# A change to a kernel

A Trainium2 kernel in raw Bass. Each change is traced through the code before it is run; then its result is given, and at the end why.

## The inputs

From the reference program:

~~~python
D_MODEL = 1024
BATCH = 1
SEQ = 1024
DEPTH = 2
CHUNK = 64
D_MIX = D_MODEL
M_HEADS = 4
M_HEAD_DIM = 128
M_WIDTH = M_HEADS * M_HEAD_DIM
CONV_K = 4
A_HEADS = 8
A_KV_HEADS = 2
A_HEAD_DIM = 64
A_WIDTH = A_HEADS * A_HEAD_DIM
A_KV_WIDTH = A_KV_HEADS * A_HEAD_DIM
WINDOW = 128
WIN_CHUNKS = WINDOW // CHUNK
ROPE_THETA = 10000.0
D_FF = 4 * D_MODEL
EPS = 1e-6
SPLIT_SIZES = (M_WIDTH, M_WIDTH, M_WIDTH, M_HEADS, M_HEADS, M_WIDTH, A_WIDTH, A_KV_WIDTH, A_KV_WIDTH)
P_IN = sum(SPLIT_SIZES)
kernel_name = 'hymba_mlstm_swa_block'
_drawn_inputs = setup_inputs
def setup_inputs(seed: int = 0) -> dict:
    key = jax.random.key(seed)
    ks = jax.random.split(key, 16)
    f32 = jnp.float32
    x = jax.random.normal(ks[0], (BATCH, SEQ, D_MODEL), f32)
    norm1_g = 1.0 + 0.02 * jax.random.normal(ks[1], (DEPTH, D_MODEL), f32)
    w_in = jax.random.normal(ks[2], (DEPTH, D_MODEL, P_IN), f32) * D_MODEL ** -0.5
    conv_w = jax.random.normal(ks[3], (DEPTH, CONV_K, 2 * M_WIDTH), f32) * CONV_K ** -0.5
    conv_b = 0.02 * jax.random.normal(ks[4], (DEPTH, 2 * M_WIDTH), f32)
    i_bias = 0.1 * jax.random.normal(ks[5], (DEPTH, M_HEADS), f32)
    f_bias = jnp.broadcast_to(jnp.linspace(3.0, 6.0, M_HEADS, dtype=f32), (DEPTH, M_HEADS)) + 0.1 * jax.random.normal(ks[6], (DEPTH, M_HEADS), f32)
    gate_b = jnp.concatenate([i_bias, f_bias], axis=-1)
    mlstm_norm_g = 1.0 + 0.02 * jax.random.normal(ks[7], (DEPTH, M_WIDTH), f32)
    q_norm_g = 1.0 + 0.02 * jax.random.normal(ks[8], (DEPTH, A_HEAD_DIM), f32)
    k_norm_g = 1.0 + 0.02 * jax.random.normal(ks[9], (DEPTH, A_HEAD_DIM), f32)
    sinks = 0.5 * jax.random.normal(ks[10], (DEPTH, A_HEADS), f32)
    w_out = jax.random.normal(ks[11], (DEPTH, D_MIX, D_MODEL), f32) * D_MIX ** -0.5
    norm2_g = 1.0 + 0.02 * jax.random.normal(ks[12], (DEPTH, D_MODEL), f32)
    w_ff1 = jax.random.normal(ks[13], (DEPTH, D_MODEL, D_FF), f32) * D_MODEL ** -0.5
    w_ff2 = jax.random.normal(ks[14], (DEPTH, D_FF, D_MODEL), f32) * D_FF ** -0.5
    return {'x': x, 'norm1_g': norm1_g, 'w_in': w_in, 'conv_w': conv_w, 'conv_b': conv_b,
            'gate_b': gate_b, 'mlstm_norm_g': mlstm_norm_g, 'q_norm_g': q_norm_g, 'k_norm_g': k_norm_g,
            'sinks': sinks, 'w_out': w_out, 'norm2_g': norm2_g, 'w_ff1': w_ff1, 'w_ff2': w_ff2}
def setup_inputs(seed=0):
    import zlib
    import numpy as np
    out = dict(_drawn_inputs(seed))
    spreads = {}
    factors = {'norm1_g': 3.334,
     'conv_b': 6.906,
     'mlstm_norm_g': 5.852,
     'q_norm_g': 8.0,
     'k_norm_g': 8.0,
     'sinks': 8.0}
    for name, (base, spread) in spreads.items():
        noise = np.random.default_rng([zlib.crc32(name.encode()), seed]).standard_normal(out[name].shape)
        drawn = base * np.exp(spread * noise) if base else spread * noise
        out[name] = __import__('jax').numpy.asarray(drawn.astype(out[name].dtype))
    for name, factor in factors.items():
        out[name] = (out[name] * factor).astype(out[name].dtype)
    return out
~~~

## The kernel

This version passes the check below. Parts that the changes do not touch are left out, as marked.

~~~python
import math
from contextlib import ExitStack
import concourse.bass as bass
from concourse import mybir
F32 = mybir.dt.float32
F32R = mybir.dt.float32r
BF16 = mybir.dt.bfloat16
ALU = mybir.AluOpType
ACT = mybir.ActivationFunctionType
AX = mybir.AxisListType
P = 128
D = 1024
S = 1024
DEPTH = 2
NT = S // P
KT = D // P
MH = 4
AH, KVH, DH = 8, 2, 64
TAPS = 4
FF = 4 * D
CH = FF // 256
EPS = 1e-6
UA, UB, UC, UF = 10, 12, 8, 4 * CH
U = UA + UB + UC + UF
GW = 258
ZG, ZA, ZV = 0, 8, 776
ZW = 5 * GW
ROWP = 64 + 64 + 8 + 8
PCOL = 8 * TAPS + 8 + 4
RING = 4
def trunk_kernel(nc, x, wtoken, wstream, rows, norm_g, cols, rope, consts, selector, out):
    LN_KAPPA = math.log(4.0 * math.sqrt(P))
    es = ExitStack()
    with es:
        def sem(name):
            return es.enter_context(nc.semaphore(name))
        start = (nc.sbuf_base + 63) // 64 * 64
        class Region:
            def __init__(self, at):
                self.at = at
            def __call__(self, name, shape, dt):
                size = 4 if dt != BF16 else 2
                for n in shape[1:]:
                    size *= n
                t = nc.alloc_sbuf_tensor_at(name, shape, dt, offset=self.at)
                self.at += (size + 31) // 32 * 32
                return t
# ... lines 48 to 52 left out
        wol = wide_w("wol", [P, KT, D], F32R)
        xs = Region(wide.at)("xs", [P, NT, D], F32)
        qk_r = Region(wide.at)
        qkT = qk_r("qkT", [P, NT, 2 * MH, P], F32)
# ... lines 57 to 131 left out
        fsc = tc("fsc", [P, MH], F32)
        ssc = tc("ssc", [P, MH], F32)
        sqj = tc("sqj", [P, MH, P], F32)
        assert tc.at <= nc.sbuf_usable_end, (tc.at, nc.sbuf_usable_end)
        tr_ = Region(hilo_at)
        pc = tr_("pc", [P, MH, P], F32)
        qe = tr_("qe", [P, MH, P], F32)
        wd = tr_("wd", [P, MH, P], F32)
        kTs = tr_("kTs", [P, MH, P], F32)
        kwn = tr_("kwn", [P, MH, P], F32)
        hn = tr_("hn", [P, MH, P], F32)
        mixf = tr_("mixf", [P, MH, P], F32)
        mxh = [tr_(f"mxh{b}", [P, KT, P], F32R) for b in range(2)]
        mxl = [tr_(f"mxl{b}", [P, KT, P], F32R) for b in range(2)]
        assert tr_.at <= ring_r.at
        tf = Region(tmp_at)
        Uh = tf("Uh", [P, 2, S], F32R)
        Ul = tf("Ul", [P, 2, S], F32R)
        rel = [tf(f"rel{b}", [P, 512], F32) for b in range(2)]
        ubf = [tf(f"ubf{b}", [P, 512], F32) for b in range(2)]
        tn = Region(max(ta.at, tf.at))
        ybuf = [tn(f"y{b}", [P, D], F32) for b in range(2)]
        junk = tn("junk", [P, D], F32)
        assert tn.at <= nc.sbuf_usable_end
        ps = es.enter_context(nc.psum_tensor("ps", [P, 8, 512], F32))
        G, SB, TB, OB = 0, 2, 4, 6
        zD = nc.dram_tensor("zD", [NT, P, ZW], F32, kind="Internal").ap()
        gD = nc.dram_tensor("gD", [MH, P, S], F32, kind="Internal").ap()
        aD = nc.dram_tensor("aD", [NT, P, 512], F32, kind="Internal").ap()
        x_t = x.rearrange("o (t p) d -> (o t) p d", p=P)
        out_t = out.rearrange("o (t p) d -> (o t) p d", p=P)
        s_pass = sem("s_pass")
        s_x = [sem(f"s_x{t}") for t in range(NT)]
        s_const = sem("s_const")
        s_par = sem("s_par")
        s_gain = sem("s_gain")
        s_raw = [sem(f"s_raw{s}") for s in range(RING)]
        w_hi, w_lo = sem("w_hi"), sem("w_lo")
        p_pe, p_act, p_dve, p_pool, p_sp = [sem(f"p_{n}") for n in ("pe", "act", "dve", "pool", "sp")]
        s_castb, s_half, s_mult = sem("s_castb"), sem("s_half"), sem("s_mult")
        n_ss, n_v, n_rs, n_y, n_tr, n_hi, n_lo = [sem(f"n_{n}") for n in ("ss", "v", "rs", "y", "tr", "hi", "lo")]
        s_spill = sem("s_spill")
        a_gN, a_abs, a_exp, a_ln, a_logf = [sem(f"a_{n}") for n in ("gN", "abs", "exp", "ln", "logf")]
        a_b, a_bN, a_aN, a_row, a_rz, a_del, a_scan = [sem(f"a_{n}") for n in ("b", "bN", "aN", "row", "rz", "del", "scan")]
        a_min, a_eM, a_eR, a_neg, a_mn, a_em, a_emN = [sem(f"a_{n}") for n in ("min", "eM", "eR", "neg", "mn", "em", "emN")]
        a_done, a_ev = sem("a_done"), sem("a_ev")
        a_out = [sem(f"a_out{b}") for b in range(4)]
        b_zq = [sem(f"b_zq{b}") for b in range(2)]
        b_gt = sem("b_gt")
        b_sq, b_ss, b_ms, b_rs, b_rc, b_rsn, b_add, b_rq = [sem(f"b_{n}") for n in ("sq", "ss", "ms", "rs", "rc", "rsn", "add", "rq")]
        b_v = [sem(f"b_v{b}") for b in range(2)]
        b_one = sem("b_one")
        b_qkt, b_qS, b_k, b_kp, b_sc, b_mx, b_nm, b_sk = [sem(f"b_{n}") for n in ("qkt", "qS", "k", "kp", "sc", "mx", "nm", "sk")]
        b_p, b_es, b_pt, b_pa, b_pd, b_pv, b_den, b_rd, b_ctx, b_ct, b_at = [
            sem(f"b_{n}") for n in ("p", "es", "pt", "pa", "pd", "pv", "den", "rd", "ctx", "ct", "at")]
        b_ao = [sem(f"b_ao{b}") for b in range(2)]
        b_go = [sem(f"b_go{b}") for b in range(2)]
        b_g, b_ev, b_c1, b_c2, b_c3, b_cv, b_th, b_si, b_gs, b_pad = [
            sem(f"b_{n}") for n in ("g", "ev", "c1", "c2", "c3", "cv", "th", "si", "gs", "pad")]
        c_in = [sem(f"c_in{b}") for b in range(2)]
        c_xt = [sem(f"c_xt{b}") for b in range(2)]
        c_one, c_z, c_wl = sem("c_one"), sem("c_z"), sem("c_wl")
        c_bc, c_st, c_kt, c_ks, c_p, c_qe, c_wd, c_kw, c_scl = [sem(f"c_{n}") for n in ("bc", "st", "kt", "ks", "p", "qe", "wd", "kw", "scl")]
        c_num, c_kv, c_up, c_dn, c_dm, c_dx, c_rr, c_r2, c_vv, c_sq, c_v2, c_rs, c_f, c_hn = [
            sem(f"c_{n}") for n in ("num", "kv", "up", "dn", "dm", "dx", "rr", "r2", "vv", "sq", "v2", "rs", "f", "hn")]
        c_ht, c_mix, c_mh, c_ml, c_op, c_x, c_ah, c_al = [sem(f"c_{n}") for n in ("ht", "mix", "mh", "ml", "op", "x", "ah", "al")]
        f_u, f_rel, f_uh, f_ub, f_ul, f_y, f_acc = [sem(f"f_{n}") for n in ("u", "rel", "uh", "ub", "ul", "y", "acc")]
        PHASES = 4
        def alone(eng):
            eng.sem_inc(s_pass, 1)
        def barrier(eng, own, others, n):
            alone(eng)
            eng.drain().then_inc(own, 1)
            for o in others:
                eng.wait_ge(o, n)
            alone(eng)
        block = es.enter_context(nc.Block())
        @block.sync
        def _(sp):
            sp.dma_start(ident[:], consts[0]).then_inc(s_const, 16)
            sp.dma_start(zst[0][:, 0:P], consts[2]).then_inc(s_const, 16)
            sp.dma_start(tri[:], consts[1]).then_inc(s_const, 16)
            sp.dma_start(sel[:], selector).then_inc(s_const, 16)
            def unit_a(l, n, slot):
                sp.wait_ge(w_lo, l * U + max(n + 1, RING))
                sp.dma_start(raw[slot][:], wtoken[l, n]).then_inc(s_raw[slot], 16)
            def unit(l, n, slot):
                sp.wait_ge(w_lo, l * U + (n + 1))
                sp.dma_start(raw[slot][:, 0:D], wstream[l, n - UA]).then_inc(s_raw[slot], 16)
            with sp.Fori(0, DEPTH) as l:
                unit_a(l, 0, 0)
                sp.dma_start(gB[:], norm_g[l, 0].partition_broadcast(P)).then_inc(s_gain, 16)
                unit_a(l, 1, 1)
                sp.dma_start(rowp[:], rows[l].partition_broadcast(P)).then_inc(s_par, 16)
                sp.dma_start(pcol[:], cols[l]).then_inc(s_par, 16)
                unit_a(l, 2, 2)
                unit_a(l, 3, 3)
                for n in range(RING, UA):
                    unit_a(l, n, n % RING)
                def load_qk(i, a):
                    sp.dma_start(zq[a][:], zD[i, :, ZA:ZA + 640]).then_inc(b_zq[a], 16)
                    sp.dma_start(ropeT[a][:], rope[i]).then_inc(b_zq[a], 16)
                for a in range(2):
                    sp.wait_ge(a_out[a], l * 160 + 6 * 16 + 1)
                    load_qk(a, a)
                for p in range(3):
                    unit(l, UA + p, (2 + p) % RING)
                sp.wait_ge(s_spill, (l + 1) * (16 * NT))
                barrier(sp, p_sp, (p_pe, p_act, p_dve, p_pool), l * PHASES + 1)
                def load_v(i, a, first):
                    sp.dma_start(v1[a][:, :, 0:DH], zD[i, :, ZA + 640:ZV].rearrange("p (g d) -> p g d", d=DH)).then_inc(b_v[a], 16)
                    sp.dma_start(v0[a][0:64, :, 0:DH], zD[i, 0:64, ZA + 640:ZV].rearrange("p (g d) -> p g d", d=DH)).then_inc(b_v[a], 16)
                    if not first:
                        sp.dma_start(v0[a][64:128, :, 0:DH], zD[i - 1, 64:128, ZA + 640:ZV].rearrange("p (g d) -> p g d", d=DH)
                                     ).then_inc(b_v[a], 16)
                def load_b(j, last):
                    if not last:
                        for a in range(2):
                            T = l * NT + j * 2 + a
                            sp.wait_ge(b_rc, T + (1 + 2))
                            alone(sp)
                            sp.wait_ge(b_rsn, T + 1)
                            alone(sp)
                            load_qk(j * 2 + (a + 2), a)
                        for k in range(3):
                            s = (2 + k) % RING
                            sp.wait_ge(w_lo, l * U + (j * 3 + k) + (UA + RING + 1))
                            sp.dma_start(raw[s][:, 0:D], wstream[l, j * 3 + (k + 3)]).then_inc(s_raw[s], 16)
                        for a in range(2):
                            sp.wait_ge(b_pv, l * NT + j * 2 + (a + 2))
                            alone(sp)
                            load_v(j * 2 + (a + 2), a, False)
                    else:
                        for k in range(RING):
                            unit(l, UA + UB + k, (1 + k) % RING)
                    for x in range(2):
                        sp.wait_ge(b_gs, (l * 4 + j) * 2 + (x + 1))
                        alone(sp)
                        sp.dma_start(gD[j, :, x * 512:(x + 1) * 512], acc[x][:]).then_inc(b_go[x], 16)
                for b in range(4):
                    sp.wait_ge(a_out[b], l * 160 + 161)
                load_v(0, 0, True)
                load_v(1, 1, False)
                with sp.Fori(0, MH - 1) as j:
                    load_b(j, False)
                load_b(MH - 1, True)
                barrier(sp, p_sp, (p_pe, p_act, p_dve, p_pool), l * PHASES + 2)
                def load_c(j, p, first):
                    i = j * 2 + p
                    if not first:
                        sp.wait_ge(c_kv, l * NT + (i - 1))
                        sp.wait_ge(c_mix, l * NT + (i - 1))
                        sp.wait_ge(c_al, l * NT + (i - 1))
                        alone(sp)
                    sp.dma_start(vaug[p][:, :, 0:P], zD[i, :, ZV:ZV + 512].rearrange("p (h d) -> p h d", h=MH)
                                 ).then_inc(c_in[p], 16)
                    sp.dma_start(att[p][:], aD[i].rearrange("p (h d) -> p h d", h=MH)).then_inc(c_in[p], 16)
                    if first and p == 0:
                        for b in range(2):
                            sp.wait_ge(b_go[b], (l + 1) * 64 + 1)
                    sp.dma_start(gst[p][:], gD[:, :, bass.ds(i * P, P)].rearrange("h p t -> p h t")
                                 ).then_inc(c_in[p], 16)
                    if not first:
                        sp.wait_ge(c_x, l * NT + i)
                        alone(sp)
                    sp.dma_start(xt[p][:], out_t[i]).then_inc(c_xt[p], 16)
                def unit_c(k):
                    if k < 6:
                        sp.wait_ge(w_lo, l * U + (UA + UB + k + 1))
                    else:
                        sp.wait_ge(c_wl, l * 4 + (k - 5))
                    sp.dma_start(raw[(1 + k) % RING][:, 0:D], wstream[l, UB + k]).then_inc(s_raw[(1 + k) % RING], 16)
                load_c(0, 0, True)
                unit_c(4); unit_c(5)
                load_c(0, 1, True)
                unit_c(6); unit_c(7)
                with sp.Fori(1, NT // 2) as j:
                    load_c(j, 0, False)
                    load_c(j, 1, False)
                sp.dma_start(gB[:], norm_g[l, 1].partition_broadcast(P)).then_inc(s_gain, 16)
                sp.wait_ge(w_lo, l * U + (UA + UB + RING + 4))
                alone(sp)
                sp.wait_ge(c_wl, l * 4 + 4)
                alone(sp)
                for k in range(RING):
                    sp.dma_start(raw[(1 + k) % RING][:, 0:D], wstream[l, UB + UC + k]).then_inc(s_raw[(1 + k) % RING], 16)
                barrier(sp, p_sp, (p_pe, p_act, p_dve, p_pool), l * PHASES + 3)
                with sp.Fori(1, CH) as c:
                    for k in range(RING):
                        sp.wait_ge(w_lo, l * U + (c * RING + k) + (UA + UB + UC + 1))
                        sp.dma_start(raw[(1 + k) % RING][:, 0:D], wstream[l, (c * RING + k) + (UB + UC)]
                                     ).then_inc(s_raw[(1 + k) % RING], 16)
                for t in range(NT):
                    sp.wait_ge(f_acc, l * (16 * CH) + ((CH - 1) * 16 + (2 * t + 2 + 4)))
                    sp.dma_start(out_t[t], xs[:, t, :]).then_inc(s_spill, 16)
                barrier(sp, p_sp, (p_pe, p_act, p_dve, p_pool), l * PHASES + 4)
            sp.wait_ge(s_spill, (DEPTH + 1) * (16 * NT))
        slotA = [3, 3, 2, 2]
        slotB = [MH, 0, MH, MH]
        slotC = [UC // RING] * RING
        slotF = [CH] * RING
        per_layer = [slotA[s] + slotB[s] + slotC[s] + slotF[s] for s in range(RING)]
        def landed(eng, l, slot, before, use):
            eng.wait_ge(s_raw[slot], (l * (16 * per_layer[slot]) + use * 16) + 16 * (before + 1))
        @block.scalar
        def _(act):
            def split_a(l, slot, before, use):
                landed(act, l, slot, before, use)
                nc.scalar.copy(whi[slot][:], raw[slot][:]).then_inc(w_hi, 1)
            def split_hi(l, slot, before, use, dst):
                landed(act, l, slot, before, use)
                nc.scalar.copy(dst, raw[slot][:, 0:D]).then_inc(w_hi, 1)
            def square(nb, t):
                act.wait_ge(s_x[t], 16)
                act.wait_ge(n_ss, nb * NT + (t + 1))
                nc.scalar.activation(junk[:], xs[:, t, :], ACT.Square, accum_out=ssA[:, t:t + 1]).then_inc(n_ss, 1)
            def norm_hi(nb, t):
                act.wait_ge(n_tr, nb * NT + (t + 1 + 2))
                bank = (TB, OB)[t % 2]
                nc.scalar.copy(hTh[:, :, t * P:(t + 1) * P],
                               ps[:, bank:bank + 2, :].rearrange("p b (k c) -> p (b k) c", c=P)).then_inc(n_hi, 1)
            act.dma_start(xs[:, 0, :], x_t[0]).then_inc(s_x[0], 16)
            for t in range(1, NT):
                act.dma_start(xs[:, t, :], x_t[t]).then_inc(s_x[t], 16)
            for t in range(NT):
                act.dma_start(out_t[t], x_t[t]).then_inc(s_spill, 16)
            with act.Fori(0, DEPTH) as l:
                def evacuate(g, t):
                    b = t % 4
                    q = g * 2 + t // 4
                    act.wait_ge(a_done, l * (5 * NT) + g * NT + (t + 1))
                    act.wait_ge(a_out[b], (l * 160 + q * 16) + 1)
                    if q == 0:
                        act.wait_ge(s_castb, 2)
                    elif g < 2:
                        act.wait_ge(a_gN, l * NT + (min(g * NT + t, NT + 3) - 3))
                    nc.scalar.copy(zst[b][:], ps[:, G + t % 2, 0:GW]).then_inc(a_ev, 1)
                    act.wait_ge(a_ev, l * (5 * NT) + g * NT + (t + 1 + 2))
                    act.dma_start(zD[t, :, g * GW:(g + 1) * GW], zst[b][:]).then_inc(a_out[b], 16)
                def square_qk(a, T, n):
                    act.wait_ge(b_zq[a], n * 32 + 32)
                    if a == 0:
                        act.wait_ge(b_rq, T + 1)
                    else:
                        act.wait_ge(b_ss, T)
                    nc.scalar.activation(rc[:], zq[a][:], ACT.Square).then_inc(b_sq, 1)
                square(l * 2, 0); square(l * 2, 1)
                split_a(l, 0, 0, 0)
                square(l * 2, 2)
                split_a(l, 1, 0, 0)
                for t in range(NT):
                    norm_hi(l * 2, t)
                    if t + 3 < NT:
                        square(l * 2, t + 3)
                    if t in (2, 3):
                        split_a(l, t, 0, 0)
                    if t >= 1:
                        evacuate(0, t - 1)
                evacuate(0, NT - 1)
                split_a(l, 0, 1, 0); split_a(l, 1, 1, 0)
                act.wait_ge(a_gN, (l + 1) * NT)
                nc.scalar.activation(gab[:].rearrange("p (t h) -> p t h", h=MH), gN[:, :, 4:8], ACT.Abs).then_inc(a_abs, 1)
                act.wait_ge(a_abs, l + 1)
                nc.scalar.activation(gex[:], gab[:], ACT.Exp, scale=-1.0).then_inc(a_exp, 1)
                act.wait_ge(a_exp, l + 1)
                nc.scalar.activation(gln[:], gex[:], ACT.Ln, bias=1.0).then_inc(a_ln, 1)
                for g in range(1, 5):
                    for t in range(NT):
                        evacuate(g, t)
                    if g == 1:
                        split_a(l, 2, 1, 0); split_a(l, 3, 1, 0)
                    elif g == 2:
                        split_a(l, 0, 1, 1); split_a(l, 1, 1, 1)
                    elif g == 3:
                        split_hi(l, 2, slotA[2], 0, whi[2][:, 0:D]); split_hi(l, 3, slotA[3], 0, whi[3][:, 0:D])
                        act.wait_ge(a_eM, l + 1)
                        nc.scalar.activation(eRow[:], eRow[:], ACT.Exp).then_inc(a_eR, 1)
                        act.wait_ge(a_em, l + 1)
                        nc.scalar.activation(emN[:], emN[:], ACT.Exp).then_inc(a_emN, 1)
                        square_qk(0, l * NT, l * 4); square_qk(1, l * NT + 1, l * 4)
                barrier(act, p_act, (p_pe, p_sp, p_dve, p_pool), l * PHASES + 1)
                def step_b(j, last):
                    T = [l * NT + j * 2, l * NT + (j * 2 + 1)]
                    H = l * 24 + j * 6
                    V = l * 16 + j * 4
                    def copy_q(a):
                        act.wait_ge(b_qkt, T[a] + 1)
                        act.wait_ge(b_sc, T[a] + 1)
                        nc.scalar.copy(qS[:], ps[:, TB, :]).then_inc(b_qS, 1)
                    def ev_conv(x):
                        act.wait_ge(b_g, H + (x + 1))
                        act.wait_ge(b_cv, V + ((x // 2) * 2 + 1))
                        nc.scalar.copy(st[:, 3 + (x % 2) * 512:3 + (x % 2) * 512 + 512], ps[:, G + x % 2, :]).then_inc(b_ev, 1)
                    def tanh_conv(x):
                        act.wait_ge(b_cv, V + (x + 1 + 1))
                        act.wait_ge(b_si, (l * 24 + j * 6) + (x + 1 - 2 + 2))
                        nc.scalar.activation(th[x % 2][:], acc[x % 2][:], ACT.Tanh, scale=0.5).then_inc(b_th, 1)
                    def tanh_gate(x):
                        act.wait_ge(b_g, H + (x + 1))
                        act.wait_ge(b_si, (l * 24 + j * 6) + (x + 1 - 2 + 2))
                        nc.scalar.activation(th[x % 2][:], ps[:, G + x % 2, :], ACT.Tanh, scale=0.5).then_inc(b_ev, 1)
                    def exps(a):
                        act.wait_ge(b_nm, T[a] + 1)
                        act.wait_ge(b_pt, T[a] + 1)
                        for h in range(AH):
                            e = nc.scalar.activation(pr[:, h, :], ps[:, SB + h // 4, (h % 4) * P:(h % 4) * P + P], ACT.Exp,
                                                     bias=nmax[:, h:h + 1])
                        e.then_inc(b_p, 1)
                        act.wait_ge(b_sk, T[a] + 1)
                        act.wait_ge(b_den, T[a] + 1)
                        nc.scalar.activation(esk[a][:], snk[:], ACT.Exp).then_inc(b_es, 1)
                    def copy_pT(a):
                        act.wait_ge(b_pt, T[a] + 2)
                        act.wait_ge(b_pv, T[a] + 1)
                        nc.scalar.copy(pT[:, 0:4, :].rearrange("p h k -> p (h k)"), ps[:, TB, :]).then_inc(b_pa, 1)
                    def store_ctx(a):
                        act.wait_ge(b_ct, T[a] + 1)
                        act.wait_ge(b_ao[1 - a], (l * 4 + j) * 16 + 16 * a + 1)
                        nc.scalar.copy(atb[:], ps[:, TB, :]).then_inc(b_at, 1)
                        act.wait_ge(b_at, T[a] + 2)
                        act.dma_start(aD[j * 2 + a], atb[:]).then_inc(b_ao[a], 16)
                    def split(k, jj):
                        s = (2 + k) % RING
                        if not (isinstance(jj, int) and jj == 0):
                            act.wait_ge(b_g, l * 24 + jj * 6 + (2 * k + 2 - 6))
                        split_hi(l, s, slotA[s], jj, whi[s][:, 0:D])
# ... lines 458 to 484 left out
                def split_out(k):
                    s = (1 + k) % RING
                    split_hi(l, s, slotA[s] + slotB[s], k // RING, woh[:, k, :])
                def decays(j, p):
                    i = j * 2 + p
                    T = l * NT + i
# ... lines 491 to 498 left out
                def squares(j, p):
                    T = l * NT + j * 2 + p
                    act.wait_ge(c_dn, T + 1)
                    for h in range(MH):
                        o = (h % 2) * (P + 2)
                        e = nc.scalar.activation(sqj[:, h, :], ps[:, OB + h // 2, o:o + P], ACT.Square, accum_out=ssc[:, h:h + 1])
                    e.then_inc(c_sq, 1)
                def mix_hi(j, p):
                    T = l * NT + j * 2 + p
                    act.wait_ge(c_mix, T + 1)
                    nc.scalar.copy(mxh[p][:, 0:4, :], mixf[:]).then_inc(c_mh, 1)
# ... lines 510 to 515 left out
                def square_x(j, p):
                    i = j * 2 + p
                    act.wait_ge(c_x, l * NT + (i + 1))
                    act.wait_ge(n_ss, (l * 2 + 1) * NT + i)
                    nc.scalar.activation(junk[:], xs[:, i - 1, :], ACT.Square, accum_out=ssA[:, bass.ds(i - 1, 1)]).then_inc(n_ss, 1)
                decays(0, 1); squares(0, 1); mix_hi(0, 1); square_x(0, 1)
                with act.Fori(1, NT // 2) as j:
# ... lines 523 to 526 left out
                def first_unit(k):
                    s = (1 + k) % RING
                    split_hi(l, s, slotA[s] + slotB[s] + slotC[s], 0, whi[s][:, 0:D])
# ... lines 530 to 536 left out
                def relu(c, k):
                    n = l * (4 * CH) + c * 4 + k
                    b = k % 2
                    act.wait_ge(f_u, n + 1)
                    act.wait_ge(f_ub, n - 1 + 2)
                    nc.scalar.activation(rel[b][:], ps[:, k, :], ACT.Relu).then_inc(f_rel, 1)
                    act.wait_ge(f_rel, n + 1)
                    nc.scalar.activation(Uh[:, k % 2, (k // 2) * 512:(k // 2) * 512 + 512], rel[b][:], ACT.Square).then_inc(f_uh, 1)
                def split_f(c, k):
                    s = (1 + k) % RING
                    if k < 2:
                        act.wait_ge(f_u, l * (4 * CH) + c * 4 + (k - 1))
                    else:
                        act.wait_ge(f_y, l * (16 * CH) + c * 16)
                    split_hi(l, s, slotA[s] + slotB[s] + slotC[s], c, whi[s][:, 0:D])
# ... lines 552 to 561 left out
        def _(pool):
            pool.sem_inc(w_lo, RING)
            nc.gpsimd.memset(half[:], -0.5).then_inc(s_half, 1)
            pool.wait_ge(s_half, 1)
            def lo(l, n, slot, hi_ap, lo_ap):
                pool.wait_ge(w_hi, l * U + n + 1)
                nc.gpsimd.tensor_tensor(lo_ap, raw[slot][:, 0:D], hi_ap.bitcast(F32), ALU.subtract).then_inc(w_lo, 1)
            def scale(nb, t):
                pool.wait_ge(n_ss, nb * NT + (t + 2))
                alone(pool)
                nc.gpsimd.tensor_scalar(ssA[:, t:t + 1], ssA[:, t:t + 1], 1.0 / D, EPS, ALU.mult, ALU.add).then_inc(n_v, 1)
                pool.wait_ge(n_v, nb * NT + (t + 1))
                nc.gpsimd.tensor_tensor(rsA[:, t:t + 1], ssA[:, t:t + 1], half[:, 0:1], ALU.pow).then_inc(n_rs, 1)
            def scales_and_units(nb, unit):
                scale(nb, 0); scale(nb, 1)
                unit(0); unit(1)
                for t in (2, 3, 4):
                    scale(nb, t)
                unit(2)
                scale(nb, 5)
                unit(3)
                for t in (6, 7):
                    scale(nb, t)
            with pool.Fori(0, DEPTH) as l:
                def tables(a, T, n):
                    pool.wait_ge(b_zq[a], n * 32 + 32)
                    pool.wait_ge(b_rc, T + 1)
                    for m in range(2):
                        g = rowp[:, m * DH:(m + 1) * DH].rearrange("p (a d) -> p a d", a=2)
                        cosb = ropeT[a][:, 0:32].unsqueeze(1).to_broadcast([P, 2, 32])
                        nc.gpsimd.tensor_tensor(gcs[a][:, m, 0, :].rearrange("p (a d) -> p a d", a=2), g, cosb, ALU.mult)
                        nc.gpsimd.tensor_tensor(gcs[a][:, m, 1, 0:32], rowp[:, m * DH + 32:m * DH + 64], ropeT[a][:, 64:96], ALU.mult)
                        e = nc.gpsimd.tensor_tensor(gcs[a][:, m, 1, 32:64], rowp[:, m * DH:m * DH + 32], ropeT[a][:, 32:64], ALU.mult)
                    e.then_inc(b_gt, 1)
# ... lines 596 to 606 left out
                def roots(a, T):
                    pool.wait_ge(b_ss, T + 1)
                    alone(pool)
                    nc.gpsimd.tensor_scalar(ssb[a][:], ssb[a][:], 1.0 / DH, EPS, ALU.mult, ALU.add).then_inc(b_ms, 1)
                    pool.wait_ge(b_ms, T + 1)
                    nc.gpsimd.tensor_tensor(rsb[a][:], ssb[a][:], half[:, 0:1].to_broadcast([P, 10]), ALU.pow).then_inc(b_rs, 1)
                def unit_a(n):
                    pool.wait_ge(w_hi, l * U + (n + 1))
                    nc.gpsimd.tensor_tensor(wlo[n % RING][:], raw[n % RING][:], whi[n % RING][:].bitcast(F32), ALU.subtract).then_inc(w_lo, 1)
# ... lines 616 to 626 left out
                def step_b(j, last):
                    lo(l, j * 3 + (UA + 2), 0, whi[0][:, 0:D], wlo[0][:, 0:D])
                    if not last:
                        T, n = l * NT + (j * 2 + 2), l * 4 + j + 1
                        tables(0, T, n); tables(1, T + 1, n)
                        lo(l, j * 3 + (UA + 3), 2, whi[2][:, 0:D], wlo[2][:, 0:D])
                        swapped(0, T)
                        roots(0, T); roots(1, T + 1)
                        lo(l, j * 3 + (UA + 4), 3, whi[3][:, 0:D], wlo[3][:, 0:D])
                        swapped(1, T + 1)
# ... lines 637 to 641 left out
                def lo_out(k):
                    lo(l, UA + UB + k, (1 + k) % RING, woh[:, k, :], wol[:, k, :])
                def att_lo(j, p):
                    T = l * NT + (j * 2 + p)
                    pool.wait_ge(c_ah, T + 1)
                    nc.gpsimd.tensor_tensor(mxl[p][:, 4:8, :], att[p][:], mxh[p][:, 4:8, :].bitcast(F32), ALU.subtract).then_inc(c_al, 1)
                def scale_c(j, p):
                    T = l * NT + (j * 2 + p)
                    pool.wait_ge(c_vv, T + 1)
                    alone(pool)
                    nc.gpsimd.tensor_scalar(vv[:], vv[:], 1.0 / P, EPS, ALU.mult, ALU.add).then_inc(c_v2, 1)
                    pool.wait_ge(c_v2, T + 1)
                    nc.gpsimd.tensor_tensor(rsc[:], vv[:], half[:, 0:MH], ALU.pow).then_inc(c_rs, 1)
                def mix_lo(j, p):
                    pool.wait_ge(c_mh, l * NT + (j * 2 + p) + 1)
                    nc.gpsimd.tensor_tensor(mxl[p][:, 0:4, :], mixf[:], mxh[p][:, 0:4, :].bitcast(F32), ALU.subtract).then_inc(c_ml, 1)
# ... lines 658 to 672 left out
                for _ in range(4):
                    pool.sem_inc(w_lo, 1)
                FB = UA + UB + UC
                lo(l, FB, 1, whi[1][:, 0:D], wlo[1][:, 0:D])
# ... lines 677 to 686 left out
        def _(pe):
            pe.sem_inc(n_tr, 2)
            for s_ in (b_sc, b_pt, b_pv):
                pe.sem_inc(s_, 1)
            pe.sem_inc(c_op, 2)
            def norm_t(nb, t):
                bank = (TB, OB)[t % 2]
                pe.wait_ge(n_y, nb * NT + (t + 1))
                pe.wait_ge(n_lo, nb * NT + (t + 1))
                for k in range(KT):
                    mm = pe.transpose(ps[:, bank + k // 4, (k % 4) * P:(k % 4) * P + P], ybuf[t % 2][:, k * P:(k + 1) * P], ident[:])
                mm.then_inc(n_tr, 1)
            def three(out_ap, pairs):
                n = 3 * len(pairs)
                c = 0
                for lh, ll, rh, rl in pairs:
                    for a, b in ((lh, rh), (lh, rl), (ll, rh)):
                        mm = pe.matmul(out_ap, a, b, start=(c == 0), stop=(c == n - 1))
                        c += 1
                return mm
            pe.wait_ge(s_const, 64)
            with pe.Fori(0, DEPTH) as l:
                def tile(g, s0, t):
                    pe.wait_ge(a_ev, l * (5 * NT) + g * NT + (t + 1))
                    pairs = []
                    for k in range(KT):
                        s, c = s0 + k // 4, (k % 4) * GW
                        pairs.append((hTh[:, k, t * P:(t + 1) * P], hTl[:, k, t * P:(t + 1) * P],
                                      whi[s][:, c:c + GW], wlo[s][:, c:c + GW]))
                    three(ps[:, G + t % 2, 0:GW], pairs).then_inc(a_done, 1)
                def group(g, s0):
                    pe.wait_ge(w_lo, l * U + g * 2 + (2 + RING))
                    for t in range(NT):
                        tile(g, s0, t)
# ... lines 721 to 728 left out
                def rows_b():
                    pe.wait_ge(a_logf, l + 1)
                    pe.matmul(ps[:, OB + 1, 0:NT * MH], tri[:], logf[:], start=True, stop=True).then_inc(a_b, 1)
                def rows_t():
                    pe.wait_ge(a_aN, l + 1)
                    pe.wait_ge(n_lo, l * (2 * NT) + (NT + 2))
                    for t in range(NT):
                        pe.matmul(ps[0:MH, SB + t // 4, (t % 4) * P:(t % 4) * P + P], bN[:, t * MH:(t + 1) * MH], ident[:], start=True, stop=True)
                        mm = pe.matmul(ps[0:MH, TB + t // 4, (t % 4) * P:(t % 4) * P + P], aN[:, t * MH:(t + 1) * MH], ident[:], start=True, stop=True)
                    mm.then_inc(a_row, 1)
                def rows_m():
                    pe.wait_ge(a_neg, l + 1)
                    for t in range(NT):
                        mm = pe.matmul(ps[:, OB + 1, 64 + t * MH:64 + (t + 1) * MH], Mneg[:, t * P:(t + 1) * P], ident[0:MH, 0:MH], start=True, stop=True)
                    mm.then_inc(a_mn, 1)
# ... lines 744 to 751 left out
                def step_b(j):
                    T = [l * NT + j * 2, l * NT + (j * 2 + 1)]
                    H = l * 24 + j * 6
# ... lines 755 to 815 left out
                    def c_t(a):
                        pe.wait_ge(b_ctx, T[a] + 2)
                        pe.wait_ge(b_pa, T[1] + 2)
                        pe.wait_ge(b_at, T[a] + 1)
                        for m in range(4):
                            mm = pe.transpose(ps[:, TB, m * P:(m + 1) * P], ctxb[:, m * P:(m + 1) * P], ident[:])
                        mm.then_inc(b_ct, 1)
# ... lines 823 to 841 left out
                def step_c(j, p, first):
                    i = j * 2 + p
                    T = l * NT + i
# ... lines 845 to 858 left out
                    for h in range(MH):
                        mm = pe.transpose(ps[:, TB + 1, h * P:(h + 1) * P], kTs[:, h, :], ident[:])
                    mm.then_inc(c_kt, 1)
                    if isinstance(j, int) and p == 1:
                        pe.wait_ge(w_lo, l * U + (UA + UB + RING + 4))
                        pe.wait_ge(c_wl, l * 4 + 4)
                    if not first:
                        project(T - 1, 1 - p, 0)
                    pe.wait_ge(c_qe, T + 1)
                    pe.wait_ge(c_wd, T + 1)
                    pe.wait_ge(c_in[p], (l * 4 + j) * 48 + 48)
                    pe.wait_ge(c_one, l * 2 + 2)
                    pe.wait_ge(c_z, l + 1)
                    if not first:
                        pe.wait_ge(c_up, T)
                        pe.wait_ge(c_hn, T)
                    for h in range(MH):
                        o = (h % 2) * (P + 2)
                        pe.matmul(ps[:, OB + h // 2, o:o + P + 1], qe[:, h, :], Cst[:, h, 0:P + 1], start=True, stop=False)
                        mm = pe.matmul(ps[:, OB + h // 2, o:o + P + 1], wd[:, h, :], vaug[p][:, h, 0:P + 1], start=False, stop=True)
                    mm.then_inc(c_num, 1)
                    pe.wait_ge(c_kw, T + 1)
                    pe.wait_ge(c_p, T + 1)
                    pe.wait_ge(c_scl, T + 1)
                    for h in range(MH):
                        o = (h % 2) * (P + 2)
                        mm = pe.matmul(ps[:, SB + h // 2, o:o + P + 1], kwn[:, h, :], vaug[p][:, h, 0:P + 1], start=True, stop=True)
                    mm.then_inc(c_kv, 1)
                    if not first:
                        project(T - 1, 1 - p, 1)
                    pe.wait_ge(c_hn, T + 1)
                    pe.wait_ge(c_wd, T + 1)
                    for h in range(MH):
                        mm = pe.transpose(ps[:, TB + 1, h * P:(h + 1) * P], hn[:, h, :], ident[:])
                    mm.then_inc(c_ht, 1)
                step_c(0, 0, True)
                step_c(0, 1, False)
                with pe.Fori(1, NT // 2) as j:
                    step_c(j, 0, False)
                    step_c(j, 1, False)
                project(l * NT + (NT - 1), 1, 0)
                project(l * NT + (NT - 1), 1, 1)
                barrier(pe, p_pe, (p_act, p_sp, p_dve, p_pool), l * PHASES + 3)
                nb = l * 2 + 1
                FB = UA + UB + UC
                def hidden_quarter(q, a):
                    o = q * 256
                    mm = three(ps[:, (q // 2) * 2 + a, (q % 2) * 256:(q % 2) * 256 + 256],
                               [(whi[1 + a][:, k * P:(k + 1) * P], wlo[1 + a][:, k * P:(k + 1) * P], hTh[:, k, o:o + 256], hTl[:, k, o:o + 256])
                                for k in range(KT)])
                    if q % 2 == 1:
                        mm.then_inc(f_u, 1)
                def mlp(c, first):
                    if first:
                        for t in range(3):
                            norm_t(nb, t)
                        for q in range(4):
                            pe.wait_ge(n_lo, nb * NT + (2 * q + 2 + 2))
                            for a in range(2):
                                if q == 0:
                                    pe.wait_ge(w_lo, l * U + (FB + a + 1 + RING))
                                hidden_quarter(q, a)
                                if 2 * q + a + 3 < NT:
                                    norm_t(nb, 2 * q + a + 3)
                    else:
                        for k in range(4):
                            n = l * (4 * CH) + c * 4 + k
                            s = 1 + k % 2
                            o = (k // 2) * 512
                            if k < 2:
                                pe.wait_ge(w_lo, l * U + c * 4 + (FB + k + 1 + RING))
                            pe.wait_ge(f_ub, n - 3 + 2)
                            mm = three(ps[:, k, :],
                                       [(whi[s][:, q * P:(q + 1) * P], wlo[s][:, q * P:(q + 1) * P], hTh[:, q, o:o + 512], hTl[:, q, o:o + 512])
                                        for q in range(KT)])
                            mm.then_inc(f_u, 1)
                    pe.wait_ge(w_lo, l * U + c * 4 + (FB + 4 + RING))
                    for t in range(NT):
                        if t % 4 == 0:
                            pe.wait_ge(f_ul, l * (4 * CH) + c * 4 + (2 if t == 0 else 4))
                            pe.wait_ge(f_uh, l * (4 * CH) + c * 4 + (2 if t == 0 else 4))
                        for n in range(2):
                            y = l * (16 * CH) + c * 16 + (t * 2 + n)
                            pe.wait_ge(f_acc, y + 1)
                            mm = three(ps[:, 4 + (t * 2 + n) % 4, :],
                                           [(Uh[:, a, t * P:(t + 1) * P], Ul[:, a, t * P:(t + 1) * P],
                                             whi[(3 + a) % 4][:, n * 512:(n + 1) * 512], wlo[(3 + a) % 4][:, n * 512:(n + 1) * 512]) for a in range(2)])
                            mm.then_inc(f_y, 1)
                mlp(0, True)
                with pe.Fori(1, CH) as c:
                    mlp(c, False)
                barrier(pe, p_pe, (p_act, p_sp, p_dve, p_pool), l * PHASES + 4)
        @block.vector
        def _(dve):
            V = nc.vector
            dve.sem_inc(n_lo, 2)
            dve.sem_inc(n_ss, 1)
            dve.sem_inc(a_ev, 2)
            for b in range(4):
                dve.sem_inc(a_out[b], 1)
            for s_ in (b_add, b_rq, b_cv, b_ctx, b_at, b_pa, b_pd, b_p, c_x):
                dve.sem_inc(s_, 1)
            for b in range(2):
                dve.sem_inc(b_ao[b], 1)
                dve.sem_inc(b_go[b], 1)
            for s_ in (b_si, b_ev, b_rc, b_den, f_ub):
                dve.sem_inc(s_, 2)
            dve.sem_inc(b_one, 1)
            dve.sem_inc(f_acc, 4)
            dve.wait_ge(s_const, 64)
            V.tensor_copy(identb[:], ident[:]).then_inc(s_castb, 1)
            V.tensor_copy(maskb[:], zst[0][:, 0:P]).then_inc(s_castb, 1)
            def scale(nb, t):
                dve.wait_ge(n_rs, nb * NT + (t + 1))
                dve.wait_ge(n_tr, nb * NT + (t + 1))
                if t == 0:
                    dve.wait_ge(s_gain, nb * 16 + 16)
                V.scalar_tensor_tensor(ybuf[t % 2][:], xs[:, t, :], rsA[:, t:t + 1], gB[:], ALU.mult, ALU.mult).then_inc(n_y, 1)
            def norm_lo(nb, t):
                bank = (TB, OB)[t % 2]
                dve.wait_ge(n_hi, nb * NT + (t + 1))
                V.tensor_tensor(hTl[:, :, t * P:(t + 1) * P], ps[:, bank:bank + 2, :].rearrange("p b (k c) -> p (b k) c", c=P),
                                hTh[:, :, t * P:(t + 1) * P].bitcast(F32), ALU.subtract).then_inc(n_lo, 1)
            def norm_f(l):
                nb = l * 2 + 1
                scale(nb, 0)
                scale(nb, 1)
                for t in range(NT):
                    norm_lo(nb, t)
                    if t + 2 < NT:
                        scale(nb, t + 2)
            with dve.Fori(0, DEPTH) as l:
                def ssq(a, T):
                    dve.wait_ge(b_sq, T + 1)
                    V.tensor_reduce(ssb[a][:], rc[:].rearrange("p (h d) -> p h d", d=DH), AX.X, ALU.add).then_inc(b_ss, 1)
                def rotate(a, T, first):
                    dve.wait_ge(b_gt, T + 1)
                    if a == 0:
                        dve.wait_ge(b_ss, T + 2)
                    for m, c0, nh in ((0, 0, AH), (1, 512, KVH)):
                        e = V.tensor_tensor(rc[:, c0:c0 + nh * DH].rearrange("p (h d) -> p h d", d=DH),
                                            zq[a][:, c0:c0 + nh * DH].rearrange("p (h d) -> p h d", d=DH),
                                            gcs[a][:, m, 0, :].unsqueeze(1).to_broadcast([P, nh, DH]), ALU.mult)
                    e.then_inc(b_rc, 1)
                    dve.wait_ge(b_rc, T + 3)
                    dve.wait_ge(b_rsn, T + 1)
                    V.tensor_tensor(rc[:], rc[:], rsn[:], ALU.add).then_inc(b_add, 1)
                    dve.wait_ge(b_add, T + 2)
                    dve.wait_ge(b_rs, T + 1)
                    if not first:
                        dve.wait_ge(b_qkt, T)
                    V.tensor_tensor(rq[:, 0:4].rearrange("p m g d -> p g m d"),
                                    rc[:, 0:512].rearrange("p (g m d) -> p g m d", g=2, d=DH),
                                    rsb[a][:, 0:AH].rearrange("p (g m) -> p g m", g=2).unsqueeze(3).to_broadcast([P, 2, 4, DH]), ALU.mult)
                    V.tensor_tensor(rq[:, 4], rc[:, 512:640].rearrange("p (g d) -> p g d", d=DH),
                                    rsb[a][:, AH:AH + 2].unsqueeze(2).to_broadcast([P, 2, DH]), ALU.mult).then_inc(b_rq, 1)
                def gates(t):
                    dve.wait_ge(a_ev, l * (5 * NT) + (t + 1 + 2))
                    V.tensor_tensor(gN[:, t, :], zst[t % 4][:, ZG:ZG + 8], rowp[:, 136:144], ALU.add).then_inc(a_gN, 1)
                scale(l * 2, 0)
                scale(l * 2, 1)
                for t in range(NT):
                    norm_lo(l * 2, t)
                    if t + 2 < NT:
                        scale(l * 2, t + 2)
                    if t == 1:
                        dve.wait_ge(s_par, (l + 1) * 32)
                        V.tensor_scalar(rowp[:, 0:DH], rowp[:, 0:DH], DH ** -0.5, None, ALU.mult).then_inc(s_mult, 1)
                        V.tensor_scalar(nsink[:], rowp[:, 128:136], -1.0, None, ALU.mult)
                    if t >= 2:
                        gates(t - 2)
                gates(NT - 2)
                gates(NT - 1)
                dve.wait_ge(a_gN, (l + 1) * NT)
                dve.wait_ge(a_ln, l + 1)
                V.scalar_tensor_tensor(logf[:].rearrange("p (t h) -> p t h", h=MH), gN[:, :, 4:8], 0.0,
                                       gln[:].rearrange("p (t h) -> p t h", h=MH), ALU.min, ALU.subtract).then_inc(a_logf, 1)
                V.memset(eRow[:], 0.0).then_inc(a_rz, 1)
                V.memset(Minit[:], 0.0).then_inc(a_rz, 1)
                dve.wait_ge(a_b, l + 1)
                V.tensor_copy(bN[:], ps[:, OB + 1, 0:NT * MH]).then_inc(a_bN, 1)
                dve.wait_ge(a_bN, l + 1)
                V.tensor_tensor(aN[:].rearrange("p (t h) -> p t h", h=MH), gN[:, :, 0:4],
                                bN[:].rearrange("p (t h) -> p t h", h=MH), ALU.subtract).then_inc(a_aN, 1)
                dve.wait_ge(a_row, l + 1)
                dve.wait_ge(a_rz, (l + 1) * 2)
                V.tensor_copy(eRow[:].rearrange("h (t c) -> h t c", c=P)[:, 1:NT, 0:1],
                              ps[0:MH, SB:SB + 2, :].rearrange("h b (t c) -> h (b t) c", c=P)[:, 0:NT - 1, P - 1:P]).then_inc(a_del, 1)
                dve.wait_ge(a_del, l + 1)
                V.tensor_tensor_scan(Mneg[:], eRow[:], ps[0:MH, TB:TB + 2, :].rearrange("h b c -> h (b c)"), 0.0, ALU.add, ALU.max).then_inc(a_scan, 1)
                dve.wait_ge(a_scan, l + 1)
                V.tensor_tensor(Minit[:, 1:NT].unsqueeze(2), Mneg[:].rearrange("h (t c) -> h t c", c=P)[:, 0:NT - 1, P - 1:P],
                                eRow[:].rearrange("h (t c) -> h t c", c=P)[:, 1:NT, 0:1], ALU.add).then_inc(a_min, 1)
                dve.wait_ge(a_min, l + 1)
                V.tensor_tensor(eRow[:].rearrange("h (t c) -> h t c", c=P), Minit[:].unsqueeze(2).to_broadcast([MH, NT, P]),
# ... lines 1054 to 1069 left out
                def step_b(j, first, last):
                    T = [l * NT + j * 2, l * NT + (j * 2 + 1)]
                    H = l * 24 + j * 6
                    W = l * 16 + j * 4
# ... lines 1074 to 1093 left out
                    def copy_pT(a):
                        dve.wait_ge(b_pt, T[a] + 2)
                        dve.wait_ge(b_pv, T[a] + 1)
                        V.tensor_copy(pT[:, 4:8, :].rearrange("p h k -> p (h k)"), ps[:, TB + 1, :]).then_inc(b_pd, 1)
# ... lines 1098 to 1127 left out
                    def silu(x):
                        dve.wait_ge(b_th, W + (x + 1))
                        hd = j + 4 * (x // 2)
                        o = (x % 2) * 4
                        V.scalar_tensor_tensor(qkT[:, o:o + 4, hd, :], th[x % 2][:].rearrange("p (t c) -> p t c", c=P), 1.0,
                                               acc[x % 2][:].rearrange("p (t c) -> p t c", c=P), ALU.add, ALU.mult).then_inc(b_si, 1)
                    def gate(x):
                        dve.wait_ge(b_ev, H + (x + 1 + 2))
                        dve.wait_ge(b_si, H + (x + 1))
                        V.tensor_scalar(acc[x % 2][:], th[x % 2][:], 1.0, pcol[:, bass.ds(j + 40, 1)], ALU.add, ALU.mult).then_inc(b_gs, 1)
                        dve.wait_ge(b_gs, (l * 4 + j) * 2 + (x - 3))
                        dve.sem_inc(b_si, 1)
                    keys(0); rotate(1, T[1], False)
                    maxima(0); keys(1); conv(0)
# ... lines 1142 to 1162 left out
                def lo_out(k):
                    dve.wait_ge(w_hi, l * U + (UA + UB + k + 1))
                    V.tensor_tensor(wol[:, k, :], raw[(1 + k) % RING][:, 0:D], woh[:, k, :].bitcast(F32), ALU.subtract).then_inc(c_wl, 1)
                def step_c(j, p, first, last):
                    i = j * 2 + p
                    T = l * NT + i
# ... lines 1169 to 1219 left out
                def residual(l, j, p):
                    i1 = (j * 2 + p) - 1
                    dve.wait_ge(c_op, l * NT + i1 + 3)
                    if p == 1:
                        dve.wait_ge(c_xt[0], (l * 4 + j) * 16 + 16)
                    else:
                        dve.wait_ge(c_xt[1], (l * 4 + j) * 16)
                    V.tensor_tensor(xs[:, i1, :], ps[:, G:G + 2, :].rearrange("p b c -> p (b c)"), xt[1 - p][:], ALU.add).then_inc(c_x, 1)
                step_c(0, 0, True, False)
                step_c(0, 1, False, False)
# ... lines 1230 to 1237 left out
                def mlp(c):
# ... lines 1239 to 1247 left out
                    for y in range(16):
                        t, n = y // 2, y % 2
                        dve.wait_ge(f_y, l * (16 * CH) + c * 16 + (y + 1))
                        V.tensor_tensor(xs[:, t, n * 512:(n + 1) * 512], ps[:, 4 + y % 4, :], xs[:, t, n * 512:(n + 1) * 512], ALU.add).then_inc(f_acc, 1)
                with dve.Fori(0, CH) as c:
                    mlp(c)
                barrier(dve, p_dve, (p_act, p_sp, p_pe, p_pool), l * PHASES + 4)
def kernel(**inputs):
# ... lines 1256 to 1260 left out
    L = DEPTH
    m3 = 3 * 512
    mo, aq = m3 + 8, m3 + 8 + 512
    def token_units(cols):
        w = token[:, :, cols:cols + GW].reshape(L, 2, 4, P, GW)
        return w.transpose(0, 1, 3, 2, 4).reshape(L, 2, P, 4 * GW)
    def channel_unit(w, cols):
        return w[:, :, cols:cols + P].reshape(L, 1, KT, P, P).transpose(0, 1, 3, 2, 4).reshape(L, 1, P, 1024)
# ... lines 1269 to 1292 left out
    for name, v in (("x", a["x"]), ("wtoken", wtoken), ("wstream", wstream), ("rows", rows), ("norm_g", norm_g),
                    ("cols", cols), ("rope", rope), ("consts", consts), ("selector", selector)):
        arrays[f"in_{name}"] = np.ascontiguousarray(v)
        args.append(nc.dram_tensor(f"in_{name}", arrays[f"in_{name}"].shape, F32, kind="ExternalInput").ap())
    args.append(nc.dram_tensor("out_y", (1, S, D), F32, kind="ExternalOutput").ap())
# ... lines 1298 to 1301 left out
~~~

## The check

Each version is built for the chip and then run in the instruction-level simulator with its race detector on. The run must end, and the outputs must be finite and agree with the reference within bounds. A version can fail by a data race, a semaphore race, a deadlock, NaN or inf, wrong values, a read of memory that it has not written, or a refusal by the build. The simulator fills memory that was never written with NaN and refuses most reads of bytes that still belong to an earlier tile.

## Change 1, to the kernel above

~~~diff
--- before.py
+++ after.py
@@ -226,6 +226,10 @@
                 sp.dma_start(pcol[:], cols[l]).then_inc(s_par, 16)
                 unit_a(l, 2, 2)
                 unit_a(l, 3, 3)
+                sp.wait_ge(s_spill, l * (32 * NT) + 1)
+                for t in range(NT):
+                    sp.wait_ge(s_x[t], 16)
+                    sp.dma_start(out_t[t], xs[:, t, :]).then_inc(s_spill, 16)
                 for n in range(RING, UA):
                     unit_a(l, n, n % RING)
                 def load_qk(i, a):
@@ -236,7 +240,7 @@
                     load_qk(a, a)
                 for p in range(3):
                     unit(l, UA + p, (2 + p) % RING)
-                sp.wait_ge(s_spill, (l + 1) * (16 * NT))
+                sp.wait_ge(s_spill, l * (32 * NT) + (16 * NT + 1))
                 barrier(sp, p_sp, (p_pe, p_act, p_dve, p_pool), l * PHASES + 1)
                 def load_v(i, a, first):
                     sp.dma_start(v1[a][:, :, 0:DH], zD[i, :, ZA + 640:ZV].rearrange("p (g d) -> p g d", d=DH)).then_inc(b_v[a], 16)
@@ -325,7 +329,7 @@
                     sp.wait_ge(f_acc, l * (16 * CH) + ((CH - 1) * 16 + (2 * t + 2 + 4)))
                     sp.dma_start(out_t[t], xs[:, t, :]).then_inc(s_spill, 16)
                 barrier(sp, p_sp, (p_pe, p_act, p_dve, p_pool), l * PHASES + 4)
-            sp.wait_ge(s_spill, (DEPTH + 1) * (16 * NT))
+            sp.wait_ge(s_spill, 2 * DEPTH * (16 * NT) + 1)
         slotA = [3, 3, 2, 2]
         slotB = [MH, 0, MH, MH]
         slotC = [UC // RING] * RING
@@ -353,8 +357,6 @@
             act.dma_start(xs[:, 0, :], x_t[0]).then_inc(s_x[0], 16)
             for t in range(1, NT):
                 act.dma_start(xs[:, t, :], x_t[t]).then_inc(s_x[t], 16)
-            for t in range(NT):
-                act.dma_start(out_t[t], x_t[t]).then_inc(s_spill, 16)
             with act.Fori(0, DEPTH) as l:
                 def evacuate(g, t):
                     b = t % 4
@@ -953,6 +955,7 @@
             V = nc.vector
             dve.sem_inc(n_lo, 2)
             dve.sem_inc(n_ss, 1)
+            dve.sem_inc(s_spill, 1)
             dve.sem_inc(a_ev, 2)
             for b in range(4):
                 dve.sem_inc(a_out[b], 1)
~~~

### Trace

1. Hunks in order.
 - SP, phase A: adds `sp.wait_ge(s_spill, l * (32 * NT) + 1)`, eight waits on `s_x[t]`, and eight DMAs `xs[:, t, :]` to `out_t[t]`, +16 each on `s_spill`.
 - SP, before barrier 1: threshold becomes `l * (32 * NT) + (16 * NT + 1)`.
 - SP, end: threshold becomes `2 * DEPTH * (16 * NT) + 1`.
 - ACT: the DRAM-to-DRAM preload `out_t[t] <- x_t[t]` is removed.
 - DVE: adds `dve.sem_inc(s_spill, 1)`.

2. Counts of `s_spill`, NT = 8. The start is 0, and DVE makes it 1. Layer 0: wait 1; eight DMAs give 1 + 128 = 129; wait 0 + 129. The end-of-layer stores give 257. Layer 1: wait 256 + 1 = 257; DMAs give 385; wait 256 + 129 = 385; end stores give 513. The final wait is 4 * 128 + 1 = 513. Every threshold equals the full sum issued so far, so none can pass on partial DMA completions.

3. Can different increments meet a wait? At threshold 1, only DVE's increment can exist, because SP issues its first spill after that wait. At 129, DVE's increment is already consumed and all eight DMAs must finish. At 257 all sixteen stores of layer 0 are required. The Trainium skill's DMA page warns about a shared semaphore with an intermediate threshold; here each wait needs the full total. No semaphore race follows.

4. Can SP hang at the new waits? DVE's increment sits before `dve.wait_ge(s_const, 64)`, so it needs nothing. ACT issues all `xs` loads before its loop, so `s_x[t]` reaches 16 unconditionally. `s_x` is never raised again, and in layer 1 the wait passes at once. The four first weight units, `gB`, `rowp` and `pcol` are issued ahead of the block, so the first splits are not blocked. Layer 1's wait for 257 needs only stores already issued in layer 0. No cycle.

5. Are the bytes of `xs` the right ones? In layer 0, `s_x[t]` at 16 means x tile t has landed, so `out_t[t]` receives x, as the removed ACT copy gave. In layer 1, `xs` holds the layer 0 output: the last writer is DVE's `V.tensor_tensor(xs[:, t, n * 512...` with `f_acc`. SP waited, for t = 0, for (CH-1)*16 + 6, and for t = 7, (CH-1)*16 + 20, which is the whole count including the preset 4; barrier 4 follows as well. The new stores repeat the same values.

6. Write against write on `out_t`. Layer 0's first stores complete before barrier 1 (129), long before the end stores. Layer 1's new stores wait for 257, meaning the end stores have landed. Layer 1's end stores come after 385. All pairs are ordered by completion semaphores rather than by queue.

7. Read of `out_t` in `load_c`: `sp.dma_start(xt[p][:], out_t[i])` stands on SP behind the 129 or 385 wait. The store from `xs` has landed in each layer. Conversely, those `xt` reads precede the end stores: `residual` waits on `c_xt` before writing `c_x`, and barrier 3 separates phases. The tail of the last tile lies in lines left out, but is unaltered.

8. Who overwrites `xs` while the new DMAs read it? `qkT` begins at the same `wide.at`. `xs` takes 8 * 1024 * 4 = 32768 bytes; `qkT` takes 8 * 8 * 128 * 4 = 32768 bytes, so the next allocation of `qk_r` starts past `xs`. `qkT` is written by `silu` in phase B, after barrier 1, and SP enters barrier 1 only once all spill reads are complete. Could a phase A tile such as `zq` be placed there? Regions in lines 57 to 131 are left out; what is printed shows `qkT` covering exactly that range. In phase A, ACT's `square` and DVE's `scale` only read `xs`, and reads do not conflict.

9. Legality. The operand is an SBUF tile of 128 partitions with contiguous 4096-byte rows, F32 to F32, issued from SP: the same form as the end-of-layer store. No cast, no PSUM. DMA issue order against later `unit_a` loads does not matter, since those touch `raw`. No SBUF space grows.

10. Removed block: ACT's preload went with `s_spill` only. No wait elsewhere printed names `s_spill`, and all three printed waits were rewritten. The old layer 1 condition (256, the end stores complete) is now covered by 257.

11. Weighing. The riskiest new access is SP's phase A read of `xs`, which aliases `qkT`; the line closing it is `sp.wait_ge(s_spill, l * (32 * NT) + (16 * NT + 1))` ahead of barrier 1. The second is the layer 1 rewrite of `out_t`, closed by the wait for 257. Only unseen aliasing leaves doubt. The forecast is that the version passes.

Verdict before the run: it passes the check (chance of passing: 90 in 100).

### Result

The version passed the check. It also gave the right result on a Trainium2 chip.

## Why change 1 passed

A near version failed with a data race:

~~~text
RaceCondition: Single-core race (core 0)
WRITE(out_y) without proper synchronization with prior op WRITE(out_y) that updates s_spill to 144, but this WRITE only waited on s_spill >= 128. Both are SDMA packets (numbered per (queue, engine) ring, over the whole run, in the order their producers registered them): prior is packets on HWDGE queue of SP (qSPDynamicHW) engines 0,1,2,3,4,5,6,7,8,9,10,11,12,13,14,15 (#189 on engine 0); current is packets on HWDGE queue of SP (qSPDynamicHW) engines 0,1,2,3,4,5,6,7,8,9,10,11,12,13,14,15 (#204 on engine 0): same ring (engine 0), but no packet from #189 up to (not including) #204 carries DMB or W [cut]
[cut]
~~~

From that version to this one:

~~~diff
--- before.py
+++ after.py
@@ -227,4 +227,5 @@
                 unit_a(l, 2, 2)
                 unit_a(l, 3, 3)
+                sp.wait_ge(s_spill, l * (32 * NT) + 1)
                 for t in range(NT):
                     sp.wait_ge(s_x[t], 16)
@@ -240,5 +241,5 @@
                 for p in range(3):
                     unit(l, UA + p, (2 + p) % RING)
-                sp.wait_ge(s_spill, l * (32 * NT) + 16 * NT)
+                sp.wait_ge(s_spill, l * (32 * NT) + (16 * NT + 1))
                 barrier(sp, p_sp, (p_pe, p_act, p_dve, p_pool), l * PHASES + 1)
                 def load_v(i, a, first):
@@ -329,5 +330,5 @@
                     sp.dma_start(out_t[t], xs[:, t, :]).then_inc(s_spill, 16)
                 barrier(sp, p_sp, (p_pe, p_act, p_dve, p_pool), l * PHASES + 4)
-            sp.wait_ge(s_spill, 2 * DEPTH * (16 * NT))
+            sp.wait_ge(s_spill, 2 * DEPTH * (16 * NT) + 1)
         slotA = [3, 3, 2, 2]
         slotB = [MH, 0, MH, MH]
@@ -955,4 +956,5 @@
             dve.sem_inc(n_lo, 2)
             dve.sem_inc(n_ss, 1)
+            dve.sem_inc(s_spill, 1)
             dve.sem_inc(a_ev, 2)
             for b in range(4):
~~~

The riskiest place is `out_t`, which SP now stores twice per layer. The end-of-layer-0 stores `sp.dma_start(out_t[t], xs[:, t, :])` are followed, across barrier 4 of the loop, by layer 1's new stores to the same DRAM rows. The line that keeps it right is `sp.wait_ge(s_spill, l * (32 * NT) + 1)`. With `dve.sem_inc(s_spill, 1)` the total is 1, 129 after the first stores, and 257 after the end stores. At l = 1 the wait is for 257, the full sum.

The near version has neither line. Its last passed wait was `l * (32 * NT) + 16 * NT`, which is 128 at l = 0. The first end store raises `s_spill` to 144. The message names just this pair: a write that updates to 144, and a write that waited only for 128. Its next wait, 384, comes after the new stores.

The Trainium skill's DMA page gives the rule: one queue or engine does not order a DMA's read or write after an earlier DMA's write, and only the full completion count shows that data has landed. The message likewise refuses the shared ring as an order between the two writes. The `xs` reads are kept from `qkT` by the wait for 129 or 385 before barrier 1.

The trace in hindsight. The forecast was right. Step 6 decided it: layer 1's new stores wait for 257, "meaning the end stores have landed", by semaphore and not by queue. Recounting 1, 129, 257, 385 and 513 agrees with step 2.

Step 10 is false: "all three printed waits were rewritten". The passing kernel printed two waits on `s_spill`; both were rewritten and the third is new.

Step 8 left a doubt about phase A tiles over `xs`, in lines left out; the clean run reports no such conflict. Step 7 set aside the tail of the last tile for the same reason, and the run shows no fault there.

To carry over. When stores issued from SP to the same DRAM rows are added in a loop, check the first new store of the next trip against the last store of the previous one: put a wait for the full completion count between them, since a barrier that waits on no such count and a shared queue do not order SP's DMA writes.
